# A change to a kernel

A Trainium2 kernel in raw Bass. Each change is traced through the code before it is run; then its result is given, and at the end why.

## The inputs

From the reference program:

~~~python
D_MODEL = 1024
BATCH = 1
SEQ = 512
DEPTH = 2
GRID_W = 64
CTX_LEN = 256
NORM_EPS = 1e-6
HEAD_DIM = D_MODEL // 16
GLA_HEADS = 4
GLA_DV = HEAD_DIM
GLA_DK = HEAD_DIM // 2
GLA_GATE_RANK = 16
GLA_TAU = 16.0
GLA_CHUNK = 64
NAT_HEADS = 4
NAT_DH = HEAD_DIM
NAT_WIN_R = 8
NAT_WIN_C = 16
DIFF_HEADS = 4
DIFF_DH = HEAD_DIM
Q_BLOCK = 128
ROPE_BASE = 10000.0
PEER_HEADS = 8
PEER_NKEYS = 128
PEER_EXPERTS = PEER_NKEYS * PEER_NKEYS
PEER_QDIM = 128
PEER_HALF = PEER_QDIM // 2
PEER_TOPK = 16
PEER_TOKEN_BLOCK = 128
GLA_WIDTH = GLA_HEADS * GLA_DV
NAT_WIDTH = NAT_HEADS * NAT_DH
DIFF_WIDTH = DIFF_HEADS * 2 * DIFF_DH
MIX_WIDTH = GLA_WIDTH + NAT_WIDTH + DIFF_WIDTH
PROJ_SIZES = (GLA_HEADS * GLA_DK, GLA_HEADS * GLA_DK, GLA_WIDTH, GLA_WIDTH, GLA_GATE_RANK, GLA_GATE_RANK,
              NAT_WIDTH, NAT_WIDTH, NAT_WIDTH, DIFF_WIDTH, DIFF_WIDTH, DIFF_WIDTH)
PROJ_WIDTH = sum(PROJ_SIZES)
kernel_name = "hybrid_gla_natten_diffattn_peer_dit"
def setup_inputs(seed: int = 0) -> dict:
    key = jax.random.key(seed)
    ks = jax.random.split(key, 21)
    D = D_MODEL
    def nrm(k, shape, s):
        return jax.random.normal(k, shape, jnp.float32) * s
    return {
        "x": nrm(ks[0], (BATCH, SEQ, D), 1.0),
        "c": nrm(ks[1], (BATCH, D), 1.0),
        "ctx": nrm(ks[2], (BATCH, CTX_LEN, D), 1.0),
        "c_ctx": nrm(ks[3], (D,), 1.0),
        "ada_w": nrm(ks[4], (DEPTH, D, 6 * D), 0.5 * D ** -0.5),
        "ada_b": nrm(ks[5], (DEPTH, 6 * D), 0.01),
        "norm1_g": 1.0 + nrm(ks[6], (DEPTH, D), 0.02),
        "norm2_g": 1.0 + nrm(ks[7], (DEPTH, D), 0.02),
        "w_in": nrm(ks[8], (DEPTH, D, PROJ_WIDTH), D ** -0.5),
        "gla_gate_up": nrm(ks[9], (DEPTH, 2, GLA_GATE_RANK, GLA_HEADS * GLA_DK), GLA_GATE_RANK ** -0.5),
        "gla_gate_b": 1.0 + nrm(ks[10], (DEPTH, 2, GLA_HEADS * GLA_DK), 0.1),
        "gla_norm_g": 1.0 + nrm(ks[11], (DEPTH, GLA_WIDTH), 0.02),
        "nat_rpb": nrm(ks[12], (DEPTH, NAT_HEADS, 2 * NAT_WIN_R - 1, 2 * NAT_WIN_C - 1), 0.1),
        "diff_lambda": nrm(ks[13], (DEPTH, 4, DIFF_DH), 0.1),
        "diff_norm_g": 1.0 + nrm(ks[14], (DEPTH, DIFF_WIDTH), 0.02),
        "w_out": nrm(ks[15], (DEPTH, MIX_WIDTH, D), MIX_WIDTH ** -0.5),
        "peer_wq": nrm(ks[16], (DEPTH, D, PEER_HEADS * PEER_QDIM), D ** -0.5),
        "peer_subkeys": nrm(ks[17], (DEPTH, 2, PEER_NKEYS, PEER_HALF), PEER_HALF ** -0.5),
        "peer_u": nrm(ks[18], (DEPTH, PEER_EXPERTS, D), D ** -0.5),
        "peer_v": nrm(ks[19], (DEPTH, PEER_EXPERTS, D), PEER_HEADS ** -0.5),
        "final_g": 1.0 + nrm(ks[20], (D,), 0.02),
    }
def setup_inputs(seed=0):
    import zlib
    import numpy as np
    out = dict(_drawn_inputs(seed))
    spreads = {}
    factors = {'ada_b': 3.184,
     'norm1_g': 5.821,
     'norm2_g': 15.387,
     'gla_gate_b': 5.074,
     'gla_norm_g': 8.0,
     'nat_rpb': 8.0,
     'diff_lambda': 5.866,
     'diff_norm_g': 37.867,
     'final_g': 8.747}
    for name, (base, spread) in spreads.items():
        noise = np.random.default_rng([zlib.crc32(name.encode()), seed]).standard_normal(out[name].shape)
        drawn = base * np.exp(spread * noise) if base else spread * noise
        out[name] = jnp.asarray(drawn.astype(out[name].dtype))
    for name, factor in factors.items():
        out[name] = (out[name] * factor).astype(out[name].dtype)
    return out
~~~

## The kernel

This version passes the check below. Parts that the changes do not touch are left out, as marked.

~~~python
from contextlib import ExitStack
from math import exp as _exp
import numpy as np
import concourse.bass as bass
from concourse import mybir
ALU = mybir.AluOpType
ACT = mybir.ActivationFunctionType
F32 = mybir.dt.float32
U8 = mybir.dt.uint8
U32 = mybir.dt.uint32
AX_X = mybir.AxisListType.X
P = 128
D = 1024
KD = D // P
DEPTH = 2
HIDDEN = 4
SEQ, CTX = 512, 256
CT, LT = CTX // P, SEQ // P
NT = CT + LT
# ... lines 20 to 22 left out
GQ, GK, GV, GR, GG = 0, 128, 256, 512, 768
# ... lines 24 to 26 left out
HEADS = 4
# ... lines 28 to 32 left out
PH, TOPK, NKEYS = 8, 16, 128
# ... lines 34 to 37 left out
ADA_PART = 2048
PROJ_RING = 2
# ... lines 40 to 70 left out
        self.nc, self.name, self.sems, self.gathers, self.stack = nc, name, [], [], ExitStack()
    def sem(self, name):
        s = self.stack.enter_context(self.nc.semaphore(f"{self.name}_{name}"))
        self.sems.append(s)
        return s
    def sb(self, name, shape, dt=F32):
        return self.stack.enter_context(self.nc.sbuf_tensor(f"{self.name}_{name}", shape, dt))
# ... lines 78 to 107 left out
class Chain:
    def __init__(self, eng, sem):
        self.eng, self.sem, self.count = eng, sem, 0
# ... lines 111 to 114 left out
    def hold(self, at):
        self.eng.wait_ge(self.sem, at)
    def __call__(self, ins):
        self.hold(self.mark(ins))
def load(eng, dst, src, sem):
    eng.dma_start(dst, src).then_inc(sem, 16)
def row_bcast(ap, n=P):
    return bass.AP(ap.tensor, ap.offset, [[0, n]] + [list(x) for x in ap.ap][-1:])
class Model:
    pass
def ada_strips(nc, m, acc, w, k):
    for strip in range(4):
# ... lines 127 to 140 stand in the diff
        sc, sh, g = scratch[:, 0:2], scratch[:, 2:4], scratch[:, 4]
        pick = st.sb("pick", [P, 2, P])
        spread = st.ps("spread", [P, 4, 512])
        cond = st.sb("cond", [2 * KD, P])
        silu_rows = st.sb("silurows", [2 * KD, P])
        rows = st.sb("rows", [P, 512])
        junk = HT[:].rearrange("p k n -> p (k n)")[:, 0:D]
# ... lines 148 to 150 left out
        consts, conds, biases = st.sem("consts"), st.sem("conds"), st.sem("biases")
        ada = [st.sem(f"ada{i}") for i in range(KD)]
        silu_ready, used, added, squared = st.sem("silu"), st.sem("used"), st.sem("added"), st.sem("squared")
        padded, silu_tr, silu_col = (st.sem(x) for x in ("padded", "silutr", "silucol"))
        x_in, ctx_in = st.sem("xin"), st.sem("ctxin")
        with nc.Block() as block:
            @block.sync
            def _(sp):
# ... lines 159 to 162 left out
                for k in range(KD):
                    sp.dma_start(w[:, k], m.ada_w[0, k * P:(k + 1) * P, 0:ADA_PART]).then_inc(ada[k], 16)
                sp.dma_start(g, row_bcast(m.a["norm1_g"][0])).then_inc(gain_in, 16)
                for c in range(2):
                    c0, wd, _ = PROJ_CHUNKS[c]
                    sp.dma_start(first_w[:, c, :, 0:wd], m.w_in[0].rearrange("(k p) n -> p k n", p=P)[
# ... lines 169 to 175 stand in the diff
                act.dma_start(m.pad[:, 48:79], m.rpb.rearrange("l h r c -> (l h r) c")).then_inc(m.rpb_in, 16)
                act.wait_ge(conds, 32)
                nc.scalar.activation(silu_rows[:], cond[:], ACT.Silu).then_inc(silu_ready, 1)
# ... lines 179 to 193 left out
            def _(pe):
# ... lines 195 to 198 left out
                for k in range(KD):
                    pe.wait_ge(ada[k], 16)
                    ada_strips(nc, m, acc, w[:, k], k).then_inc(used, 1)
                pe.wait_ge(picked, 8)
                for stream in range(2):
# ... lines 204 to 206 left out
                    for strip in range(4):
                        two = slice(32 * strip, 32 * strip + 2)
                        pe.wait_ge(added, strip + 1)
                        mm = nc.tensor.matmul(spread[:, strip], pick[two, stream], rows[two], start=True, stop=True)
                    mm.then_inc(spreads, 1)
            @block.vector
            def _(dve):
                nc.vector.memset(m.pad[:], 0.0).then_inc(padded, 1)
                dve.wait_ge(silu_tr, 1)
                nc.vector.tensor_copy(m.silu[:].rearrange("p s k -> p (s k)"), tr[:, 0:2 * KD]).then_inc(silu_col, 1)
                dve.wait_ge(consts, 16)
                for strip in range(4):
                    for stream in range(2):
                        one = m.small[32 * strip:32 * strip + 2, 32 * strip + 1 - stream:32 * strip + 2 - stream]
                        nc.vector.tensor_copy(pick[32 * strip:32 * strip + 2, stream], stretch(one, P)).then_inc(picked, 1)
                dve.wait_ge(biases, 64)
                dve.wait_ge(used, KD)
                for strip in range(4):
                    row = rows[32 * strip:32 * strip + 2]
                    nc.vector.tensor_tensor(row, row, acc[32 * strip:32 * strip + 2], ALU.add).then_inc(added, 1)
                dve.wait_ge(gain_in, 16)
                for stream in range(2):
                    dve.wait_ge(spreads, stream + 1)
                    nc.vector.scalar_tensor_tensor(out=sc[:, stream].rearrange("p (a n) -> p a n", a=2), in0=spread[:, 2:4], scalar=1.0,
                                                   in1=g.rearrange("p (a n) -> p a n", a=2), op0=ALU.add, op1=ALU.mult).then_inc(scales, 1)
def mod_row(m, l, ctx, which):
    return m.mods[l].rearrange("s (w d) -> s w d", w=6)[ctx, which]
def norm_modulate(nc, m, l, gain, which, t0, t1, HT, st, block, ht, rows_of, H=None, after=None, ready=False):
# ... lines 235 to 239 left out
    rows, ssq, mean, root, inv = (st.sem(x) for x in ("mod_rows", "ssq", "mean", "root", "inv"))
# ... lines 241 to 267 left out
    def _(dve):
        def coefficients():
            dve.wait_ge(rows, 16 * (1 + len(streams)))
            for s in streams:
                nc.vector.scalar_tensor_tensor(out=sc[:, s], in0=sc[:, s], scalar=1.0, in1=g,
                                               op0=ALU.add, op1=ALU.mult).then_inc(coef, 1)
# ... lines 274 to 276 left out
        nc.vector.tensor_scalar(stat[:, 1, t0:t1], m.ssq[:, t0:t1], 1.0 / D, EPS, ALU.mult, ALU.add).then_inc(mean, 1)
# ... lines 278 to 287 left out
        for i, t in enumerate(tiles):
# ... lines 289 to 296 left out
    def _(pool):
        if not ready:
            pool.wait_ge(shifts, 16 * len(streams))
        for i, t in enumerate(tiles):
            pool.wait_ge(hs, i + 1)
            b = i % 2 if own else t
            nc.gpsimd.tensor_tensor(h[:, b], h[:, b], sh[:, 0 if t < CT else 1], ALU.add).then_inc(hb, 1)
    @block.tensor
    def _(pe):
        for i, t in enumerate(tiles):
# ... lines 307 to 310 left out
            for k in range(KD):
                mm = nc.tensor.transpose(tr[:, i % 2, k // 4, (k % 4) * P:(k % 4 + 1) * P],
                                         h[:, i % 2 if own else t, k * P:(k + 1) * P], m.ident)
            mm.then_inc(trs, 1)
            if after is not None:
                after(pe, i)
def project(nc, m, l, HT, PR, w, scratch):
    last = l == DEPTH - 1
    first = l == 0
    WR, BANKS, AR = PROJ_RING, 3, 2
# ... lines 321 to 334 stand in the diff
            table = scratch[:, 5, 0:14 * GRID_W].rearrange("p (r c) -> p r c", c=GRID_W)
            table_in, table_out, windowed = (st.sem(x) for x in ("tablein", "tableout", "windowed"))
        chunks = [x for x in PROJ_CHUNKS if x[2] or not last or t1 > CT]
        work = [(c, t) for c in range(len(chunks)) for t in range(t1) if chunks[c][2] or not last or t >= CT]
        kept = st.sem("kept")
        with nc.Block() as block:
            def product(pe, i):
                c, t = work[i]
# ... lines 343 to 346 left out
                if i == 0 or work[i - 1][0] != c:
# ... lines 348 to 353 left out
                for k in range(KD):
                    mm = nc.tensor.matmul(acc[:, i % BANKS, 0:wd], HT[:, k, t * P:(t + 1) * P], w[:, c % WR, k, 0:wd],
                                          start=k == 0, stop=k == KD - 1)
                mm.then_inc(prods, 1)
# ... lines 358 to 360 left out
            norm_modulate(nc, m, l, m.a["norm1_g"][l], 0, 0, t1, HT, st, block, ht, scratch, after=early, ready=first)
            def window_table(sp, n):
# ... lines 363 to 366 left out
                row = m.rpb_pad[0:1]
                for half in range(2):
                    src = bass.AP(row.tensor, (15 * n + 1 - half) * GRID_W * P + GRID_W - 1, [[P - 1, GRID_W], [GRID_W * P, 14], [1, GRID_W]])
# ... lines 370 to 373 left out
            def _(sp):
                for c, (c0, wd, _) in enumerate(chunks):
                    if first and c < WR:
                        continue
                    if c >= WR:
                        sp.wait_ge(prods, sum(x[0] <= c - WR for x in work))
# ... lines 380 to 387 left out
            def _(pool):
                if not first:
                    return
                for n in range(DEPTH * HEADS):
# ... lines 392 to 405 stand in the diff
                        ada_strips(nc, m, mod, ada[:, n % AR], n % KD).then_inc(used, 1)
            @block.scalar
            def _(act):
                if not first:
                    for t in range(t1, NT):
# ... lines 411 to 426 stand in the diff
                for i, (c, t) in enumerate(work):
# ... lines 428 to 441 stand in the diff
        "gla_norm_g", "nat_rpb", "diff_lambda", "diff_norm_g", "w_out", "peer_wq", "peer_subkeys", "peer_u",
        "peer_v", "final_g"]
def build(nc, a, out, stop=None, keep=None):
# ... lines 445 to 447 left out
    m.ada_w, m.ada_b, m.rpb, m.w_in = a["ada_w"], a["ada_b"], a["nat_rpb"], a["w_in"]
    m.c_small, m.c_rope, m.c_levels = a["small"], a["rope"], a["levels"]
    m.a = a
    m.mods = nc.dram_tensor("mods", (DEPTH, 2, 6 * D), F32, kind="Internal").ap()
    m.rpb_pad = nc.dram_tensor("rpb_pad", (DEPTH * HEADS * 15, GRID_W, P), F32, kind="Internal").ap()
    with ExitStack() as ctx:
        def sb(name, shape, dt=F32):
            return ctx.enter_context(nc.sbuf_tensor(name, shape, dt))
        m.pr = nc.dram_tensor("kept", (HIDDEN * P, PROJ), F32, kind="Internal").ap()
        m.bias = nc.dram_tensor("window_bias", (DEPTH, HEADS, P, 14 * GRID_W), F32, kind="Internal").ap()
        m.X = sb("X", [P, NT, D])
        m.silu = sb("silu", [P, 2, KD])
# ... lines 460 to 475 left out
def layer(nc, m, l, stop, out):
    t0 = CT if l == DEPTH - 1 else 0
    with nc.sbuf_tensor(f"Y{l}", [P, NT, D], F32) as Y:
        with nc.sbuf_tensor(f"PR{l}", [P, NT, PROJ], F32) as PR:
            with nc.sbuf_tensor(f"HT{l}", [P, KD, TOK], F32) as HT, nc.sbuf_tensor(f"W{l}", [P, PROJ_RING, KD, 512], F32) as w:
# ... lines 481 to 502 left out
def gla(nc, m, l, PR, Y):
# ... lines 504 to 506 left out
    with ExitStack() as ctx:
        def sb(name, shape):
            return ctx.enter_context(nc.sbuf_tensor(f"gla{l}_{name}", shape, F32))
        QT, KT = sb("QT", [P, TOK]), sb("KT", [P, TOK])
        B = sb("B", [P, 2, NT, P + 1])
        QW = sb("QW", [P, 2, TOK])
        S = sb("S", [P, 2, NT, 256])
        gla_gates(nc, m, l, PR, QT, KT, B, QW, S, orders)
        gla_scores(nc, m, l, t0, PR, Y, QT, KT, B, QW, S, orders)
def gla_gates(nc, m, l, PR, QT, KT, B, QW, S, orders):
    with Stage(nc, f"gates{l}") as st:
# ... lines 518 to 532 left out
        with nc.Block() as block:
# ... lines 534 to 538 left out
            def _(pe):
                pe.wait_ge(small, 32)
                nc.tensor.transpose(acc[:, 0, 0:2], brow[:], m.small[0:2, 0:2]).then_inc(btr, 1)
                for t in range(NT):
# ... lines 543 to 548 left out
                    for d in range(2):
                        mm = nc.tensor.transpose(tr[0:16, t % 2, (2 + d) * P:(3 + d) * P],
# ... lines 551 to 643 left out
def gla_scores(nc, m, l, t0, PR, Y, QT, KT, B, QW, S, orders):
    tiles = [(d, t) for d in range(2) for t in range(t0, NT)]
    n_dir = NT - t0
    BANKS = 6
    OPERANDS_AT, EVACUATE_AT = 1, 3
    with Stage(nc, f"glascore{l}") as st:
# ... lines 650 to 653 left out
        A = st.sb("A", [P, 2, HEADS, P])
        levels = A[:].rearrange("p b h i -> p (b h) i")
        sc = st.ps("sc", [P, BANKS, 512])
        O = st.ps("O", [P, 2, 512])
# ... lines 658 to 661 left out
        with nc.Block() as block:
# ... lines 663 to 709 left out
            def _(pe):
                def output(n):
# ... lines 712 to 717 left out
                    for h in range(HEADS):
                        mm = nc.tensor.matmul(O[:, n % 2, 64 * h:64 * h + 64], A[:, n % 2, h], PR[:, t, GV + 64 * h:GV + 64 * h + 64],
# ... lines 720 to 804 left out
def attention(nc, m, l, PR, Y, kind):
# ... lines 806 to 818 left out
    with Stage(nc, f"{kind}{l}") as st:
        QT, KT = st.sb("QT", [P, CQ, 2, TOK]), st.sb("KT", [P, CQ, TOK])
        E = st.sb("E", [P, 2, maps, TOK])
        AT = st.sb("AT", [P, 2, TOK])
        stat = st.sb("stat", [P, 3, 16])
        S = st.ps("S", [P, 2, 1024])
        tr = st.ps("tr", [P, 2, 512])
        O = st.ps("O", [P, 2, 512])
# ... lines 827 to 849 left out
        with nc.Block() as block:
# ... lines 851 to 884 left out
            def _(pe):
# ... lines 886 to 897 left out
                def score(u):
                    t, h = units[u]
                    for j in range(maps):
# ... lines 901 to 905 left out
                        for a, b in ((0, 512), (512, TOK)) if wide[u] else ((0, CTX),):
                            mm = nc.tensor.matmul(S[:, g % 2, a:b], q, KT[:, c, a:b], start=True, stop=True)
                        mm.then_inc(scores, 1)
                def output(u):
# ... lines 910 to 916 left out
                    for c in range(nk):
                        mm = nc.tensor.matmul(O[:, u % 2, 0:dv], AT[:, u % 2, c * P:(c + 1) * P],
# ... lines 919 to 921 left out
                for u, (t, h) in enumerate(units):
# ... lines 923 to 929 left out
                    for c in range(keys[u] // P):
                        mm = nc.tensor.transpose(tr[:, c // 4, (c % 4) * P:(c % 4 + 1) * P], E[:, u % 2, 0, c * P:(c + 1) * P], m.ident)
# ... lines 932 to 936 left out
            def _(act):
                for t in range(NT):
# ... lines 939 to 942 left out
                    for half in range(2):
                        rows = slice(64 * half, 64 * half + 64)
# ... lines 945 to 1096 left out
def key_scores(nc, pe, s, sems, ps, step, queries):
    if step:
        pe.wait_ge(sems.searched, 2 * step)
    for n in range(2 * step, 2 * step + 2):
        h = n % PH
        for half in range(2):
            rows = slice(64 * half, 64 * half + 64)
            mm = nc.tensor.matmul(key_place(ps, n, half), queries[rows, h],
                                  s.sub[rows], start=True, stop=True)
    mm.then_inc(sems.keyed, 1)
def search(nc, dve, link, s, sems, ps, n):
# ... lines 1108 to 1113 left out
    at = link.mark(ins)
# ... lines 1115 to 1124 left out
    at = link.mark(ins)
# ... lines 1126 to 1130 left out
    for first, last, width, at in ((0, WIDE, TOPK, 0), (WIDE, TOPK, WIDE, WIDE * TOPK)):
        rows = last - first
# ... lines 1133 to 1135 left out
    at = link.mark(ins)
# ... lines 1137 to 1139 left out
    at = link.mark(nc.vector.max(top[:, 0:8], cand))
# ... lines 1141 to 1143 left out
    at = link.mark(nc.vector.match_replace(rest, top[:, 0:8], cand, NEG))
    yield
    link.hold(at)
    at = link.mark(nc.vector.max(top[:, 8:16], rest))
    yield
    link.hold(at)
    at = link.mark(nc.vector.max_index(pos[:, 8:16], top[:, 8:16], rest))
# ... lines 1151 to 1155 left out
def split_places(nc, link, s, first, count):
    heads = slice(first * TOPK, (first + count) * TOPK)
    pos = s.pos[:, first:first + count].rearrange("p h k -> p (h k)")
    part, partf, rank = s.part[:, :, heads], s.partf[:, :, heads], s.sel[:, 2, heads]
    nc.vector.tensor_scalar(part[:, 0], pos, 4, None, ALU.logical_shift_right)
    at = link.mark(nc.vector.tensor_copy(partf[:, 1], pos))
    yield
    link.hold(at)
    at = link.mark(nc.vector.tensor_scalar(partf[:, 0], partf[:, 1], float(WIDE * TOPK), float(WIDE - TOPK), ALU.is_ge, ALU.mult))
    yield
    link.hold(at)
    at = link.mark(nc.vector.tensor_scalar(part[:, 1], partf[:, 0], float(TOPK - 1), None, ALU.add))
    yield
    link.hold(at)
    at = link.mark(nc.vector.tensor_tensor(part[:, 1], pos, part[:, 1], ALU.bitwise_and))
# ... lines 1171 to 1174 left out
    at = link.mark(nc.vector.tensor_scalar(pos, pos, 2, None, ALU.logical_shift_right))
    yield
    link.hold(at)
    at = link.mark(nc.vector.tensor_copy(rank, pos))
    yield
    link.hold(at)
    at = link.mark(nc.vector.scalar_tensor_tensor(out=partf[:, 0], in0=rank, scalar=float(WIDE - TOPK), in1=partf[:, 0],
                                                  op0=ALU.add, op1=ALU.max))
    yield
    link.hold(at)
def choose(nc, link, s, sems, l, place, first):
# ... lines 1186 to 1188 left out
        at = link.mark(nc.vector.tensor_tensor(s.hot[:], stretch(s.partf[:, half, heads].rearrange("p (n o) -> p n o", o=1), TOPK),
                                               bcast(s.iota, 1, HH * TOPK), ALU.is_equal))
# ... lines 1191 to 1193 left out
        at = link.mark(nc.vector.tensor_tensor(hot, hot, bcast(s.idxf[:, half, first:first + HH], 2, TOPK), ALU.mult))
        yield
        link.hold(at)
        at = link.mark(nc.vector.tensor_reduce(s.sel[:, half, heads], s.hot[:], AX_X, ALU.add))
        yield
        link.hold(at)
    at = link.mark(nc.vector.scalar_tensor_tensor(out=s.sel[:, 2, heads], in0=s.sel[:, 0, heads], scalar=float(NKEYS),
                                                  in1=s.sel[:, 1, heads], op0=ALU.mult, op1=ALU.add))
    yield
    link.hold(at)
    at = link.mark(nc.vector.tensor_scalar(s.chosen[:, place, heads], s.sel[:, 2, heads], float(l * EXPERTS), None, ALU.add))
# ... lines 1205 to 1208 left out
def soften(nc, dve, link, s, sems, j, place):
    dve.wait_ge(sems.soft, j + 1)
    soft = s.soft[:].rearrange("p (h k) -> p h k", k=TOPK)
    at = link.mark(nc.vector.tensor_reduce(s.sums[:, 0], soft, AX_X, ALU.add))
    yield
    link.hold(at)
    at = link.mark(nc.vector.reciprocal(s.sums[:, 1], s.sums[:, 0]))
# ... lines 1216 to 1219 left out
def retrieve(nc, dve, link, s, sems, ps, l, j, place):
    for h in range(PH):
        yield from search(nc, dve, link, s, sems, ps, PH * j + h)
    shift_scores(nc, s, sems)
    yield from split_places(nc, link, s, 0, PH)
    for first in (0, PH // 2):
        yield from choose(nc, link, s, sems, l, place, first)
    yield from soften(nc, dve, link, s, sems, j, place)
def retrieve_by_halves(nc, dve, link, s, sems, ps, l):
    for first in (0, PH // 2):
        for h in range(first, first + PH // 2):
            yield from search(nc, dve, link, s, sems, ps, h)
        yield from split_places(nc, link, s, first, PH // 2)
# ... lines 1233 to 1238 left out
def search_sems(st):
    sems = Model()
    sems.queries, sems.keyed, sems.searched, sems.shifted, sems.soft, sems.chosen, sems.gated, sems.chain = (
        st.sem(x) for x in ("queries", "keyed", "searched", "shifted", "soft", "chosen", "gated", "chain"))
    return sems
def experts(nc, m, l, t0, Y, out):
    tiles = list(range(NT - HIDDEN, NT)) + list(range(CT, NT - HIDDEN)) + list(range(t0, CT))
    T = len(tiles)
    n_heads = T * HEADS
    rstat = m.rstat
    GROUPS, GROUP = 32, 4
# ... lines 1250 to 1258 stand in the diff
    PLACES = 2 * RING
    V_ALL = T * SLOTS
    streams = [0, 1] if t0 < CT else [0]
    norm_streams = [0, 1] if t0 < CT else [1]
    with Stage(nc, f"experts{l}") as st:
        s = Model()
        s.U, s.V = st.sb("U", [P, RING, D]), st.sb("V", [P, RING, D])
        w_out, wq = s.U, s.V
        s.H = Y
        s.QT = st.sb("QT", [P, NT, PH, P])
        rows = s.QT[:, 1:NT].rearrange("p t h n -> p t (h n)")
        n_s = len(norm_streams)
        g, sc, sh = rows[:, 0], rows[:, 1:1 + n_s], rows[:, 1 + n_s:1 + 2 * n_s]
        lent = st.sb("lent", [P, KD * TOK])
        HT = lent[:].rearrange("p (k n) -> p k n", n=TOK)
        s.spread, s.part_out = lent[:, 0:P * 32], lent[:, P * 32:P * 32 + D]
# ... lines 1275 to 1282 stand in the diff
        s.val, s.idx = st.sb("val", [P, 2, PH, TOPK]), st.sb("idx", [P, 2, PH, TOPK], U32)
        s.top, s.pos = st.sb("top", [P, PH, TOPK]), st.sb("pos", [P, PH, TOPK], U32)
        s.rest, s.cand = st.sb("rest", [P, 2, NKEYS]), st.sb("cand", [P, 256])
        sub_rows = s.cand[:, 0:NKEYS].rearrange("n (s d) -> n s d", s=2)
        s.idxf, s.part, s.partf = st.sb("idxf", [P, 2, PH, TOPK]), st.sb("part", [P, 2, SLOTS], U32), st.sb("partf", [P, 2, SLOTS])
        s.hot, s.sel = st.sb("hot", [P, SLOTS // 2, TOPK]), st.sb("sel", [P, 3, SLOTS])
        s.soft, s.sums = st.sb("soft", [P, SLOTS]), st.sb("sums", [P, 2, PH])
# ... lines 1290 to 1296 left out
        mod = st.ps("mod", [P, 512])
        out_acc, turn = acc[:, 0], acc[:, 1]
        sems = search_sems(st)
        ug, vg = m.ug, m.vg
        st.gathers = ug + vg
# ... lines 1302 to 1304 left out
        means, roots, normed, coefs, ytrs, turns, ev0, ev1, prods, scaled1, added1 = (st.sem(x) for x in (
            "means", "roots", "normed", "coefs", "subtr", "turns", "ev0", "ev1", "prods", "resid", "xadded"))
# ... lines 1307 to 1310 left out
        xdone, next_rows, next_shift, next_coef, next_sq, next_mean, next_root, next_hs = (st.sem(x) for x in (
            "xdone", "nextrows", "nextshift", "nextcoef", "nextsq", "nextmean", "nextroot", "nexth"))
        next_turns, next_ht, next_prods, next_ev = (st.sem(x) for x in ("nextturns", "nextht", "nextprods", "nextev"))
# ... lines 1314 to 1320 stand in the diff
        order += [("h", T - 1)]
        place = {what: n for n, what in enumerate(order)}
        between = {0: [], 1: [("y", 2)], 2: [("h", 1), ("y", 3)]}
# ... lines 1324 to 1326 left out
        next_sc, next_sh = (s.QT[:, x].rearrange("p h n -> p (h n)") for x in (4, 5))
        next_g = lent[:, P * 32 + D:P * 32 + 2 * D]
        next_h = Y[:, 0]
# ... lines 1330 to 1343 stand in the diff
        final_g, final_in, final_out = next_g, st.sem("finalin"), st.sem("finalout")
        def h_bank():
            return acc[:, 1].rearrange("p a b -> p (a b)")
        def turned_into(kind, i):
            return turn_out[:, i % 2] if kind == "y" else HT[:, :, tiles[i] * P:(tiles[i] + 1) * P]
        wide = sorted((tiles[i], i) for i in range(2, T))
        QUERIES = 4 + PH
        def query_banks(i):
            return [tr[:], mod[:]] if i == 0 else [acc[:, 0, 0], acc[:, 0, 1]]
# ... lines 1353 to 1371 left out
        with nc.Block() as block:
            @block.gpsimd
            def _(pool):
                pool.wait_ge(prods, 2 * T)
# ... lines 1376 to 1410 left out
            def _(sp):
                sp.dma_start(gain[:], row_bcast(m.a["diff_norm_g"][l])).then_inc(gains, 16)
# ... lines 1413 to 1416 left out
                for x in range(2):
                    sp.dma_start(gate_row[:, x], row_bcast(mod_row(m, l, 1 - x, 2))).then_inc(gate_in, 16)
                sp.dma_start(g, row_bcast(m.a["norm2_g"][l])).then_inc(coef_in, 16)
                for x, stream in enumerate(norm_streams):
                    sp.dma_start(sc[:, x], row_bcast(mod_row(m, l, 1 - stream, 4))).then_inc(coef_in, 16)
                for x, stream in enumerate(norm_streams):
                    sp.dma_start(sh[:, x], row_bcast(mod_row(m, l, 1 - stream, 3))).then_inc(shift_in, 16)
# ... lines 1424 to 1427 left out
                for stream in streams:
                    sp.dma_start(s.G[:, stream], row_bcast(mod_row(m, l, stream, 5))).then_inc(gates, 16)
                if not more:
                    sp.wait_ge(qprods, QUERIES)
                    sp.dma_start(final_g, row_bcast(m.a["final_g"])).then_inc(final_in, 16)
                    for i, t in enumerate(tiles):
                        sp.wait_ge(next_hs, i + 1)
# ... lines 1435 to 1460 stand in the diff
                def evacuate(kind, i):
                    act.wait_ge(turns, place[kind, i] + 1)
# ... lines 1463 to 1470 left out
                def queries(i):
                    for b, bank in enumerate(query_banks(i)):
# ... lines 1473 to 1497 left out
                for h in range(PH):
# ... lines 1499 to 1581 left out
            def _(pe):
                def transposes(kind, i):
# ... lines 1584 to 1589 left out
                    for k in range(KD):
                        if kind == "y" and k == KD // 2:
                            pe.wait_ge(normed, i + 1)
                        mm = nc.tensor.transpose(turn[:, k // 4, (k % 4) * P:(k % 4 + 1) * P],
                                                 Y[:, tiles[i], k * P:(k + 1) * P], m.ident)
                    mm.then_inc(turns, 1)
                def project_out(i, half):
# ... lines 1597 to 1603 left out
                    for k in range(KD):
                        mm = nc.tensor.matmul(out_acc[:, half], turn_out[:, i % 2, k], w_out[:, k, half * 512:(half + 1) * 512],
                                              start=k == 0, stop=k == KD - 1)
                    mm.then_inc(prods, 1)
                def queries(i, banks=(0, 1)):
# ... lines 1609 to 1613 left out
                    for b, bank in enumerate(query_banks(i)):
# ... lines 1615 to 1618 left out
                        for c in range(4):
                            h = 4 * b + c
                            for k in range(KD):
                                mm = nc.tensor.matmul(bank[:, c * P:(c + 1) * P], wq[:, k, h * P:(h + 1) * P],
                                                      HT[:, k, tiles[i] * P:(tiles[i] + 1) * P], start=k == 0, stop=k == KD - 1)
                        mm.then_inc(qprods, 1)
                def wide_queries(h):
                    pe.wait_ge(qev, 3 + h)
                    for k in range(KD):
                        mm = nc.tensor.matmul(acc[:, 0, h % 2, 0:len(wide) * P].rearrange("p (b n) -> p b n", n=2 * P),
                                              wq[:, k, h * P:(h + 1) * P], wide_columns(HT[:, k]),
                                              start=k == 0, stop=k == KD - 1)
                    mm.then_inc(qprods, 1)
# ... lines 1632 to 1666 left out
                def next_turn(i):
                    pe.wait_ge(next_hs, i + 1)
                    if i == 0:
                        pe.wait_ge(sems.searched, PH * T)
# ... lines 1671 to 1674 left out
                    for k in range(KD):
                        mm = nc.tensor.transpose(ps[:, k // 4, (k % 4) * P:(k % 4 + 1) * P], next_h[:, k * P:(k + 1) * P], m.ident)
                    mm.then_inc(next_turns, 1)
                def next_product(u):
                    c, i = units[u]
                    if u == 0:
                        pe.wait_ge(next_ht, 2 * (HIDDEN - 1))
                    elif u == EARLY_UNITS:
                        pe.wait_ge(next_ht, 2 * HIDDEN)
                    if i == 0:
                        pe.wait_ge(next_win[c % 2], 16 * (c // 2 + 1))
                    if u >= 2:
                        pe.wait_ge(next_ev, u - 1)
                    for k in range(KD):
# ... lines 1689 to 1702 stand in the diff
                        pe.wait_ge(spread, j)
# ... lines 1704 to 1726 stand in the diff
                                next_turn(i)
                        for u in range(len(EARLY_AT)):
                            if EARLY_AT[u] == g:
                                next_product(u)
                    if more and j == T - 1 and g in TAIL_UNITS_AT:
                        next_product(BEFORE + TAIL_UNITS_AT.index(g))
# ... lines 1733 to 1738 left out
                def weighted_sum(i, g):
# ... lines 1740 to 1747 left out
                    for half in range(2):
                        for c in range(GROUP):
                            e = 32 * c + g
                            mm = nc.tensor.matmul(acc[32 * c:32 * c + 32, 0, half], s.spread[:, e * 32:e * 32 + 32],
                                                  place_of(v_number(V * GROUP + c))[0][:, 512 * half:512 * half + 512],
                                                  start=g == 0, stop=g == GROUPS - 1)
                    mm.then_inc(sums, 1)
# ... lines 1755 to 1764 left out
            def _(dve):
# ... lines 1766 to 1777 left out
                def residual(i):
                    t = tiles[i]
                    for half in range(2):
                        dve.wait_ge(prods, 2 * i + half + 1)
# ... lines 1782 to 1839 left out
                def add_out(j):
# ... lines 1841 to 1850 left out
                    nc.vector.tensor_tensor(m.X[:, tiles[j]], m.X[:, tiles[j]], s.part_out, ALU.add).then_inc(xdone, 1)
# ... lines 1852 to 1857 left out
                def next_coefficients():
                    dve.wait_ge(next_rows, 32)
                    nc.vector.scalar_tensor_tensor(out=next_sc, in0=next_sc, scalar=1.0, in1=next_g,
                                                   op0=ALU.add, op1=ALU.mult).then_inc(next_coef, 1)
                def next_average(i):
                    dve.wait_ge(next_sq, i + 1)
                    nc.vector.tensor_scalar(stat[:, 1, i:i + 1], stat[:, 0, i:i + 1], 1.0 / D, EPS, ALU.mult, ALU.add).then_inc(next_mean, 1)
                def next_norm(i):
# ... lines 1866 to 1868 left out
                    else:
                        dve.wait_ge(next_coef, 1)
                        dve.wait_ge(next_shift, 16)
                    link(nc.vector.reciprocal(stat[:, 1, i:i + 1], stat[:, 2, i:i + 1]))
# ... lines 1873 to 1882 stand in the diff
                        nc.vector.tensor_scalar(stat[:, 1, i:i + 1], stat[:, 0, i:i + 1], 1.0 / D, EPS, ALU.mult, ALU.add).then_inc(next_mean, 1)
                    else:
# ... lines 1885 to 1889 left out
                for j in range(T):
                    adding = add_out(j - 1) if j else iter(())
                    for k in range(SLOTS):
                        rows, done, count = place_of(u_number(j, k))
# ... lines 1894 to 1896 left out
                        nc.vector.tensor_tensor_reduce(out=rows, in0=rows, in1=h_bank(),
                                                       scale=1.0, scalar=0.0, op0=ALU.mult, op1=ALU.add,
# ... lines 1899 to 1903 left out
                            nc.vector.tensor_copy(s.turned[:, j % 2], tr[:, 0:P]).then_inc(turned, 1)
                        elif j == 0:
# ... lines 1906 to 1913 stand in the diff
                    weigh(j)
                    if j < T - 1:
                        for _ in retrieve(nc, dve, link, s, sems, ps, l, j + 1, (j + 1) % 2):
                            pass
                    if more and j == T - 2:
                        next_coefficients()
                        for i in range(HIDDEN - 1):
                            next_average(i)
                        for i in range(HIDDEN):
# ... lines 1923 to 1930 stand in the diff
                    close(T - 1, 0)
                    close(T - 1, 1)
def kernel(**inputs):
# ... lines 1934 to 1943 left out
    out = nc.dram_tensor("out_dram", (1, SEQ, D), F32, kind="ExternalOutput").ap()
# ... lines 1945 to 1947 left out
~~~

## The check

Each version is built for the chip and then run in the instruction-level simulator with its race detector on. The run must end, and the outputs must be finite and agree with the reference within bounds. A version can fail by a data race, a semaphore race, a deadlock, NaN or inf, wrong values, a read of memory that it has not written, or a refusal by the build. The simulator fills memory that was never written with NaN and refuses most reads of bytes that still belong to an earlier tile. The race detector takes semaphore waits and drains, with what follows from them, as order. Queue order serves between TensorE's matmuls and transposes, except in the row-tile case below; on another engine it does not order a compute instruction's write after an earlier compute instruction's read, whatever the distance. It also counts as data races, when nothing orders them, two engines on one PSUM bank and 32-partition quadrant, reads included; two matmuls from different row tiles of one tiling mode into one bank and quadrant; and two Pool instructions in which different Q7 cores both read or both write the same 16 partitions, the cores being counted from each operand's start partition. A wait on an engine's compute instruction covers its earlier compute instructions. Most reads of SBUF or PSUM bytes last written under another tensor's name are refused, padding included.

## Change 1, to the kernel above

~~~diff
--- before.py
+++ after.py
@@ -127,14 +127,14 @@
         mm = nc.tensor.matmul(acc[32 * strip:32 * strip + 2], m.silu[:, :, k], w[:, 512 * strip:512 * strip + 512],
                               start=k == 0, stop=k == KD - 1)
     return mm
-def ada_bias(eng, m, rows, part, sem):
+def ada_bias(eng, m, rows, l, part, sem):
     for strip in range(4):
-        b = m.ada_b[0:1, ADA_PART * part + 512 * strip:ADA_PART * part + 512 * strip + 512]
+        b = m.ada_b[l:l + 1, ADA_PART * part + 512 * strip:ADA_PART * part + 512 * strip + 512]
         eng.dma_start(rows[32 * strip:32 * strip + 2], bass.AP(b.tensor, b.offset, [[0, 2], [1, 512]])).then_inc(sem, 16)
-def ada_store(eng, m, rows, part, sem):
+def ada_store(eng, m, rows, l, part, sem):
     for strip in range(4):
         at = ADA_PART * part + 512 * strip
-        eng.dma_start(m.mods[0][:, at:at + 512], rows[32 * strip:32 * strip + 2]).then_inc(sem, 16)
+        eng.dma_start(m.mods[l][:, at:at + 512], rows[32 * strip:32 * strip + 2]).then_inc(sem, 16)
 def setup(nc, m, PR, HT, first_w, scratch):
     with Stage(nc, "setup") as st:
         w = PR[:].rearrange("p t n -> p (t n)")[:, 0:KD * ADA_PART].rearrange("p (k n) -> p k n", k=KD)
@@ -169,7 +169,7 @@
                         :, :, c0:c0 + wd]).then_inc(m.first_w[c], 16)
             @block.scalar
             def _(act):
-                ada_bias(act, m, rows, 0, biases)
+                ada_bias(act, m, rows, 0, 0, biases)
                 act.dma_start(m.X[:, 0:CT, :], m.ctx.rearrange("(t p) d -> p t d", p=P)).then_inc(ctx_in, 16)
                 act.dma_start(m.X[:, CT:NT, :], m.x.rearrange("(t p) d -> p t d", p=P)).then_inc(x_in, 16)
                 act.wait_ge(padded, 1)
@@ -321,14 +321,14 @@
     t1 = NT - HIDDEN if last else NT
     EARLY = min(t1 - 1, BANKS)
     TABLES_AT = [[], [], [0, 1], [2, 3], [4, 5], [6], [7]]
-    ADA_FROM, ADA_STEP, PARTS = NT + 2, 2, (1, 2)
+    ADA_FROM, PARTS = 4, ((0, 1), (0, 2), (1, 0), (1, 1), (1, 2))
     with Stage(nc, f"proj{l}") as st:
         acc = st.ps("acc", [P, BANKS, 512])
         ws = [st.sem(f"w{i}") for i in range(WR)]
         prods, ev = st.sem("prods"), st.sem("ev")
         ht = st.sem("ht0"), st.sem("ht1")
         if first:
-            ada, rows = st.sb("ada", [P, AR, ADA_PART]), st.sb("rows", [P, len(PARTS), 512])
+            ada, rows = st.sb("ada", [P, AR, ADA_PART]), st.sb("rows", [P, 2, 512])
             mod = st.ps("mod", [P, 512])
             adas = [st.sem(f"ada{i}") for i in range(AR)]
             biases, used, added, stored = (st.sem(x) for x in ("biases", "used", "added", "stored"))
@@ -392,14 +392,16 @@
                     pool.wait_ge(table_in, 32 * (n + 1))
                     nc.gpsimd.tensor_tensor(table, table, bcast(m.window, 1, 14), ALU.add).then_inc(windowed, 1)
             ADA_N = len(PARTS) * KD if first else 0
-            def ada_step(i):
-                return (i - ADA_FROM) // ADA_STEP if i >= ADA_FROM and (i - ADA_FROM) % ADA_STEP == 0 else ADA_N
+            def ada_steps(i):
+                if i < ADA_FROM:
+                    return range(0)
+                last_step = ADA_N if i == len(work) - 1 else min(i - ADA_FROM + 1, ADA_N)
+                return range(min(i - ADA_FROM, ADA_N), last_step)
             @block.tensor
             def _(pe):
                 for i in range(EARLY, len(work)):
                     product(pe, i)
-                    n = ada_step(i)
-                    if n < ADA_N:
+                    for n in ada_steps(i):
                         pe.wait_ge(adas[n % AR], 16 * (n // AR + 1))
                         if n and n % KD == 0:
                             pe.wait_ge(added, 4 * (n // KD))
@@ -411,16 +413,22 @@
                         act.dma_start(PR[:, t], m.pr[(t - t1) * P:(t - t1 + 1) * P]).then_inc(kept, 16)
                     act.wait_ge(kept, 16 * HIDDEN)
                     return
-                for p, part in enumerate(PARTS):
-                    ada_bias(act, m, rows[:, p], part, biases)
+                for p in range(2):
+                    ada_bias(act, m, rows[:, p], *PARTS[p], biases)
                 for n in range(ADA_N):
                     if n >= AR:
                         act.wait_ge(used, n - AR + 1)
-                    k, at = n % KD, ADA_PART * PARTS[n // KD]
-                    act.dma_start(ada[:, n % AR], m.ada_w[0, k * P:(k + 1) * P, at:at + ADA_PART]).then_inc(adas[n % AR], 16)
-                for p, part in enumerate(PARTS):
-                    act.wait_ge(added, 4 * (p + 1))
-                    ada_store(act, m, rows[:, p], part, stored)
+                    p, k = n // KD, n % KD
+                    if p and k == KD // 2:
+                        act.wait_ge(added, 4 * p)
+                        ada_store(act, m, rows[:, (p - 1) % 2], *PARTS[p - 1], stored)
+                    if p and k == KD - 1 and p + 1 < len(PARTS):
+                        act.wait_ge(stored, 64 * p)
+                        ada_bias(act, m, rows[:, (p + 1) % 2], *PARTS[p + 1], biases)
+                    at = ADA_PART * PARTS[p][1]
+                    act.dma_start(ada[:, n % AR], m.ada_w[PARTS[p][0], k * P:(k + 1) * P, at:at + ADA_PART]).then_inc(adas[n % AR], 16)
+                act.wait_ge(added, 4 * len(PARTS))
+                ada_store(act, m, rows[:, (len(PARTS) - 1) % 2], *PARTS[-1], stored)
                 act.wait_ge(stored, 64 * len(PARTS))
             @block.vector
             def _(dve):
@@ -428,14 +436,14 @@
                     c0, wd, _ = chunks[c]
                     dve.wait_ge(prods, i + 1)
                     nc.vector.tensor_copy(PR[:, t, c0:c0 + wd], acc[:, i % BANKS, 0:wd]).then_inc(ev, 1)
-                    n = ada_step(i)
-                    if n < ADA_N and n % KD == KD - 1:
+                    for n in ada_steps(i):
+                        if n % KD < KD - 1:
+                            continue
                         p = n // KD
-                        if p == 0:
-                            dve.wait_ge(biases, 64 * len(PARTS))
+                        dve.wait_ge(biases, 64 * max(2, p + 1))
                         dve.wait_ge(used, n + 1)
                         for strip in range(4):
-                            row = rows[32 * strip:32 * strip + 2, p]
+                            row = rows[32 * strip:32 * strip + 2, p % 2]
                             nc.vector.tensor_tensor(row, row, mod[32 * strip:32 * strip + 2], ALU.add).then_inc(added, 1)
 SMALL = P + 256 + GRID_W + 16
 _INS = ["x", "c", "ctx", "c_ctx", "ada_w", "ada_b", "norm1_g", "norm2_g", "w_in", "gla_gate_up", "gla_gate_b",
@@ -1250,9 +1258,6 @@
     RGROUPS = RING // GROUP
     u_rows, v_rows = (m.a[n].rearrange("l e d -> (l e) d") for n in ("peer_u", "peer_v"))
     more = l + 1 < DEPTH
-    CW = 256
-    CHUNKS = 6 * D // CW
-    MOD_AT, FIRST_ADD = [4, 22], 104
     STEP_AT = [0, 4, 8, 12]
     OUT_AT = 4
     TURNED_AT = [76] + [48] * (T - 1)
@@ -1275,8 +1280,6 @@
         s.G = st.sb("G", [P, 2, D])
         gate_row = s.G
         turn_out = st.sb("YT", [P, 2, KD, P])
-        s.ada = turn_out[:].rearrange("p a k n -> p (a k n)").rearrange("p (k c) -> p k c", c=CW)
-        s.rows = st.sb("adarows", [2, 2 * CW])
         half_out = st.sb("half", [P, 2, 512])
         gain, s.sub = st.sb("gain", [P, 512]), st.sb("sub", [P, NKEYS])
         stat = st.sb("stat", [P, 3, NT])
@@ -1314,7 +1317,6 @@
         next_win, next_stored = [st.sem(f"nextw{b}") for b in range(2)], [st.sem(f"nextst{b}") for b in range(4)]
         etr, wtr, turned, spread = (st.sem(x) for x in ("etr", "wtr", "turned", "spread"))
         held_h = st.sem("heldh")
-        adas, rows_in, modded, added, stored = (st.sem(x) for x in ("adas", "rowsin", "modded", "added", "stored"))
         order = [("y", 0), ("y", 1), ("h", 0), ("y", 2), ("h", 1), ("y", 3), ("h", 2)]
         for i in range(4, T):
             order += [("y", i), ("h", i - 1)]
@@ -1330,14 +1332,13 @@
         next_HT = Y[:, NT - HIDDEN:NT].rearrange("p t d -> p (t d)").rearrange("p (k n) -> p k n", k=KD)
         next_out = half_out[:].rearrange("p a (b n) -> p (a b) n", b=2)
         WIDTHS = [240] * 12 + [PROJ - 12 * 240]
-        ROWS_AT = 4 * (T - 1) - 1
         units = [(c, i) for c in range(2) for i in range(HIDDEN - 1)] + [(c, HIDDEN - 1) for c in range(2)]
         units += [(c, i) for c in range(2, len(WIDTHS)) for i in range(HIDDEN)]
         EARLY_UNITS = 2 * (HIDDEN - 1)
         last_unit = {c: max(u for u, x in enumerate(units) if x[0] == c) for c in range(len(WIDTHS))}
-        TURN_AT = [18, 20, 22, 27]
-        EARLY_AT = [23, 23, 24, 24, 25, 25] + [g for g in range(28, 32) for _ in range(2)]
-        BESIDE_U = 16
+        TURN_AT = [18, 20, 22, 30]
+        EARLY_AT = [23, 24, 25, 26, 27, 28]
+        BESIDE_U = 22
         BEFORE = len(EARLY_AT) + BESIDE_U
         TAIL_UNITS_AT = [2 + n for n in range(len(units) - BEFORE)]
         CLOSE_AT = [OUT_AT + 12, OUT_AT + 16]
@@ -1435,26 +1436,12 @@
                         sp.dma_start(out[0, (t - CT) * P:(t - CT + 1) * P], Y[:, t]).then_inc(final_out, 16)
                     sp.wait_ge(final_out, 16 * T)
                 if more:
-                    sp.wait_ge(prods, 2 * T)
-                    w, b = m.ada_w[l + 1].rearrange("(k p) n -> p k n", p=P), m.ada_b[l + 1:l + 2]
-                    for i in range(CHUNKS):
-                        if i:
-                            sp.wait_ge(modded, i)
-                        sp.dma_start(s.ada, w[:, :, i * CW:(i + 1) * CW]).then_inc(adas, 16)
-                        if i == ROWS_AT:
-                            sp.wait_ge(sems.searched, PH * T)
-                            sp.dma_start(next_g, row_bcast(m.a["norm1_g"][l + 1])).then_inc(next_rows, 16)
-                            sp.dma_start(next_sc, row_bcast(mod_row(m, l + 1, 0, 1))).then_inc(next_rows, 16)
-                            sp.dma_start(next_sh, row_bcast(mod_row(m, l + 1, 0, 0))).then_inc(next_shift, 16)
-                        if i % 2 == 0:
-                            if i:
-                                sp.wait_ge(stored, 16 * (i // 2))
-                            for row in range(2):
-                                sp.dma_start(s.rows[row:row + 1], b[:, i * CW:(i + 2) * CW]).then_inc(rows_in, 16)
-                        else:
-                            sp.wait_ge(added, i // 2 + 1)
-                            sp.dma_start(m.mods[l + 1][:, (i - 1) * CW:(i + 1) * CW], s.rows[:]).then_inc(stored, 16)
-                    sp.wait_ge(stored, 16 * (CHUNKS // 2))
+                    sp.wait_ge(sems.searched, PH * T)
+                    sp.dma_start(next_g, row_bcast(m.a["norm1_g"][l + 1])).then_inc(next_rows, 16)
+                    sp.dma_start(next_sc, row_bcast(mod_row(m, l + 1, 0, 1))).then_inc(next_rows, 16)
+                    sp.dma_start(next_sh, row_bcast(mod_row(m, l + 1, 0, 0))).then_inc(next_shift, 16)
+                    sp.wait_ge(next_rows, 32)
+                    sp.wait_ge(next_shift, 16)
                 sp.wait_ge(gates, 16 * len(streams))
             @block.scalar
             def _(act):
@@ -1689,14 +1676,6 @@
                         mm = nc.tensor.matmul(ps[:, u % 2, 0:WIDTHS[c]], next_HT[:, k, i * P:(i + 1) * P],
                                               next_w[:, c % 2, k, 0:WIDTHS[c]], start=k == 0, stop=k == KD - 1)
                     mm.then_inc(next_prods, 1)
-                def modulation(i):
-                    pe.wait_ge(adas, 16 * (i + 1))
-                    if i >= 2 and i % 2 == 0:
-                        pe.wait_ge(added, i // 2)
-                    for k in range(KD):
-                        mm = nc.tensor.matmul(mod[0:2, i % 2 * CW:i % 2 * CW + CW], m.silu[:, :, k], s.ada[:, k],
-                                              start=k == 0, stop=k == KD - 1)
-                    mm.then_inc(modded, 1)
                 def turn_experts(j):
                     pe.wait_ge(sems.chosen, 2 * j + 2)
                     if j:
@@ -1704,23 +1683,16 @@
                     nc.tensor.transpose(tr[:, 0:P], s.chosen[:, j % 2], m.ident).then_inc(etr, 1)
                 def first_step():
                     for h in range(PH):
-                        if more and h in (0, 4):
-                            modulation(h // 4)
                         wide_queries(h)
                     turn_experts(0)
                 def beside_u(j):
                     turn_experts(j)
-                    if more:
-                        modulation(4 * j)
-                        modulation(4 * j + 1)
-                        if j == T - 1:
-                            for u in range(len(EARLY_AT), BEFORE):
-                                next_product(u)
+                    if more and j == T - 1:
+                        for u in range(len(EARLY_AT), BEFORE):
+                            next_product(u)
                 def beside_v(j, g):
                     if j < T - 1 and g in STEP_AT:
                         scores(j + 1, STEP_AT.index(g))
-                    if more and g in MOD_AT:
-                        modulation(4 * j + 2 + MOD_AT.index(g))
                     if more and j == T - 2:
                         for i in range(HIDDEN):
                             if TURN_AT[i] == g:
@@ -1873,10 +1845,6 @@
                     link(nc.vector.scalar_tensor_tensor(out=next_h, in0=m.X[:, tiles[i]], scalar=stat[:, 1, i:i + 1], in1=next_sc,
                                                         op0=ALU.mult, op1=ALU.mult))
                     nc.vector.tensor_tensor(next_h, next_h, next_sh, ALU.add).then_inc(next_hs, 1)
-                def add_rows(i):
-                    dve.wait_ge(modded, 2 * (i + 1))
-                    dve.wait_ge(rows_in, 32 * (i + 1))
-                    nc.vector.tensor_tensor(s.rows[:], s.rows[:], mod[0:2], ALU.add).then_inc(added, 1)
                 def close(i, part):
                     if part == 0:
                         dve.wait_ge(next_sq, i + 1)
@@ -1906,8 +1874,6 @@
                             next(rest_of_first, None)
                         if not more and j and k in CLOSE_AT:
                             close(j - 1, CLOSE_AT.index(k))
-                        if more and k == FIRST_ADD:
-                            add_rows(2 * j)
                     if j == 0:
                         for _ in soften(nc, dve, link, s, sems, 0, 0):
                             pass
@@ -1923,8 +1889,6 @@
                             if i == HIDDEN - 2:
                                 next_average(HIDDEN - 1)
                             next_norm(i)
-                    if more:
-                        add_rows(2 * j + 1)
                 for _ in add_out(T - 1):
                     pass
                 if not more:
~~~

### Trace

1. The hunks in order.
   - `ada_bias`, `ada_store`: a layer argument `l` indexes `m.ada_b` and `m.mods`.
   - `setup`: the one caller passes `0, 0`.
   - `project` constants: `ADA_FROM` 4, five (layer, part) pairs, and `rows` `[P, 2, 512]`, now a ring of two.
   - `ada_steps`: a range of steps per work item. The PE loop runs over it into PSUM `mod`.
   - ACT: two biases first, then loads, stores and further biases interleaved (`biases`, `used`, `added`, `stored`, `adas`).
   - DVE: adds into `rows[..., p % 2]` with `biases` waits of `64 * max(2, p + 1)`.
   - `experts`: the layer-1 modulation goes away (`s.ada`, `s.rows`, five semaphores, `modulation`, `add_rows`). `TURN_AT`, `EARLY_AT` and `BESIDE_U` change, and the SP row loads lose their surroundings.

2. Do all 40 steps run? `ADA_N` = 5 * 8 = 40. `TABLES_AT` has seven entries, and 3104 columns in chunks of at most 512 make at least seven chunks. Seven chunks by six tiles give `len(work)` = 42. At i = 4 the range is (0, 1), at i = 20 it is (16, 17), and at i = 41 it is (37, 40). PE starts at `EARLY` = min(5, 3) = 3, before the first step. Every n from 0 to 39 occurs once, on PE and on DVE alike. This closes.

3. Can PE and DVE block each other? Step n = 7 comes at i = 11, and PE then does product 12 before n = 8 waits for `added` 4. DVE at i = 11 needs `prods` 12 and `used` 8, both already issued by PE. The other adds come at i = 19, 27, 35 and 41. At i = 41, PE issues product 41 and then 37, 38 and 39; DVE copies, skips 37 and 38, and waits for `used` 40. No cycle there.

4. `mod` between parts: n = 8 starts a new group with `start=k == 0` and clears quadrants that DVE was reading. `pe.wait_ge(added, 4 * (n // KD))` puts it after the four adds. The four strips write four different quadrants with all 128 rows of the array, so no two row tiles meet. This closes.

5. The load ring: ACT waits for `used` n - 1 before load n into slot n % 2, so step n - 2 has finished reading. PE waits for `adas[n % 2]` at 16 * (n // 2 + 1), and no later load on that semaphore can be in flight then. This closes.

6. ACT order against the others. At p = 1, k = 4 (n = 12) ACT waits for `added` 4, which needs steps 0 to 7, all loaded. At n = 15 it waits for `stored` 64, which needs only its own stores. After the loop it waits for `added` 20. No deadlock.

7. Reuse of the `rows` slots. Part 2's bias goes into slot 0 at n = 15 after `stored` 64. By then only part 0's four stores have been issued, so 64 is the whole of them. At n = 23 `stored` 128 is all of parts 0 and 1, and at n = 31 it is 192. The final wait is 320, all 20 stores. Those waits are exact, so the reloads of the slots are ordered after the stores.

8. Is `biases` equally exact? Issued at the start: 8 DMAs, 128. DVE at p = 0 waits for 128, and part 2's biases follow `stored` 64, which follows `added` 4, which follows that wait. So 128 is exact at p = 0, and at p = 1 DVE has already seen it.

9. At p = 2, DVE (i = 27) runs `dve.wait_ge(biases, 64 * max(2, p + 1))`, that is 192. Part 2's biases were issued by ACT at n = 15, bringing the issued sum to 192. Part 3's are issued by ACT at n = 23, after `used` 22 and `stored` 128. Is part 3's issue after DVE's wait for 192? `stored` 128 follows from `added` 8, which is the add of part 1, and that one waited for only 128. `used` 22 comes from PE, which at n = 16 waited for `added` 8 and not for part 2's add. No wait on ACT names `biases`. So nothing orders part 3's four DMAs after the wait for 192.

10. The dependence even runs the other way. Part 2's add needs `used` 24, so PE step 23, whose load ACT issues after part 3's biases in the same iteration. Part 3's biases are thus always issued before part 2's add can run. Two sets of DMAs on one semaphore are therefore out together, with up to 256 increments able to count towards 192.

11. Does the common ACT queue save it? The Trainium skill's DMA page says completion is not FIFO per issuing engine, and that two DMAs in flight on one semaphore can let a wait pass before the earlier one has fully landed. Three of part 2's strips and one of part 3's make 192 as well. Does the distance of eight loads help? The loads raise their own semaphores `adas`, not `biases`. The suspicion stands: a wait that different increments can meet.

12. The same recurs at p = 3: part 4's biases go out at n = 31, and DVE waits for 256 for the add of step 31. At p = 4 the wait is for 320, the whole sum, and is exact.

13. Layer 1's modulation reads in `experts`: `m.mods[1]` columns 0 to 2047 come from pair (1, 0), stored before `act.wait_ge(stored, 64 * len(PARTS))` ends the projection block. Rows 2 to 5 of layer 0 come from (0, 1) and (0, 2). All are written before use.

14. The removed SP block took `prods` 2T with it, which guarded `s.ada` inside `turn_out`; no such load is left. `next_g`, `next_sc` and `next_sh` still follow `sems.searched` PH * T, as before, which is after the last key scores from `QT`. The new waits for `next_rows` 32 and `next_shift` 16 are whole sums.

15. The unit schedule: 13 widths give 6 + 2 + 44 = 52 units. Six early, 22 beside u and 24 in the tail at g = 2 to 25, below 32, make 52. `TURN_AT[3]` = 30 still follows the six early units, and unit 6 waits for `next_ht` 8 afterwards. The ACT side of these evacuations is among the left-out lines, so its order is not judged.

16. Space: `rows` in `project` keeps two rows of 512 and `experts` loses `adarows`. No growth.

17. Weighing: schedule, deadlock, buffer reuse and data flow close. What remains is the shared `biases` count at p = 2 and p = 3, which holds on every schedule as missing order. The forecast is a semaphore race on `biases`.

Verdict before the run: it fails with a semaphore race (chance of passing: 14 in 100).

### Result

The version failed with a semaphore race.

~~~text
SemaphoreRace: DVE (I-1248) waits for semaphore $152 proj0_biases >= 192, which can be met by Activation (I-1093) (incremented it to 144), Activation (I-1094) (incremented it to 160), Activation (I-1095) (incremented it to 176), Activation (I-1096) (incremented it to 192) and also by Activation (I-1119) (incremented it to 208), Activation (I-1120) (incremented it to 224), Activation (I-1121) (incremented it to 240), Activation (I-1122) (incremented it to 256): on hardware the wait may pass after either.
~~~

## Trying a fix

Steps 9 and 10 found it: DVE I-1248 is part 2's wait for 192 on `proj0_biases`, I-1093 to I-1096 are part 2's biases, I-1119 to I-1122 part 3's. ACT must see each set landed before issuing the next; one wait also covers step 12's 256.

~~~diff
--- before.py
+++ after.py
@@ -425,4 +425,5 @@
                     if p and k == KD - 1 and p + 1 < len(PARTS):
                         act.wait_ge(stored, 64 * p)
+                        act.wait_ge(biases, 64 * (p + 1))
                         ada_bias(act, m, rows[:, (p + 1) % 2], *PARTS[p + 1], biases)
                     at = ADA_PART * PARTS[p][1]
~~~

At p = 1, 2 and 3 ACT now waits for 128, 192 and 256, each the whole sum issued so far, before the next four DMAs. Their increments follow all those that the DVE wait counts, so none can stand in for them. The wait needs only DMAs already issued, so no cycle appears. The remaining risk is a second fault in the left-out evacuation order of `experts`, whose unit schedule changed; steps 14 and 15 make that less likely. Chance of passing: 84 in 100.

The patched version passed the check.

The pass confirms that the added wait removes the ambiguity at 192 and 256; the patched version was not run on a chip. It cures the fault: each refill now follows the landing of every bias issued before it. At p = 1 the wait is redundant, since `stored` 64 already implies 128. ACT waits once more before issuing part 3's or part 4's biases, and the loads behind them.

## Why change 1 failed

The printed message gives the deciding rule: a wait that different sets of increments can meet is a semaphore race; the DMA page of the Trainium skill has the related case, two DMAs in flight on one semaphore, where a wait for less than their sum can pass before the earlier one has landed. An increment that a wait does not count is safe if ordered after that wait or after the increments it counted; the patch supplies the second order. Before the change every bias was issued up front and one wait took the whole sum of 128.

The trace in hindsight. The forecast was right. Steps 9 and 10 decided it: no wait of ACT between the issue at n = 15 and the issue at n = 23 names `biases`. Step 11 added the skill's rule on queue order.

Step 10 is false in "Two sets of DMAs on one semaphore are therefore out together": the code fixes that part 3 is issued before part 2's add, not that the sets overlap. Part 2's DMAs may already have landed, so the sets need not overlap.

Step 2's 42 work items rest on the left-out `PROJ_CHUNKS`; step 15 left the ACT evacuations unjudged. The second ambiguous wait, 256 in step 12, is cured in the patched version by the same line.

To carry over. When a change turns one up-front batch of DMAs into a ring on a single semaphore, check that each refill is issued only after a wait for the previous batch on that semaphore, the issuer's own or the consumer's; a gate on an older batch's stores serves if the wait that those stores follow also covered the previous batch, as at p = 1 here but not at p = 2 or p = 3.
